# A change to a kernel

A Trainium2 kernel in raw Bass. Each change is traced through the code before it is run; then its result is given, and at the end why.

## The inputs

From the reference program:

~~~python
D_MODEL = 1024
BATCH = 1
SEQ = 256
DEPTH = 2
GRID_W = 64
CTX_LEN = 256
N_MIXERS = 4
BLOCK = 128
WINDOW = 128
WIN_HEADS = 16
WIN_KV = 4
WIN_HD = 64
AX_HEADS = 8
AX_KV = 2
AX_HD = 128
ML_HEADS = 4
ML_DK = 128
ML_DV = 256
ML_CHUNK = 128
D_FF = 2816
ROPE_THETA = 10000.0
EPS = 1e-6
NEG = -1e30
DEPTH_2 = 1
HEAD_DIM = 64
N_NSA_HEADS = 8
N_NSA_KV = 2
NSA_GROUP = N_NSA_HEADS // N_NSA_KV
N_FOX_HEADS = 8
D_NSA = N_NSA_HEADS * HEAD_DIM
D_FOX = N_FOX_HEADS * HEAD_DIM
D_MIX = D_NSA + D_FOX
D_KV = N_NSA_KV * HEAD_DIM
D_PROJ = D_NSA + 6 * D_KV + 3 * N_NSA_HEADS + 3 * D_FOX + N_FOX_HEADS
CMP_BLOCK = 32
CMP_STRIDE = 16
CMP_HIDDEN = 128
SEL_BLOCK = 64
SEL_TOPK = 16
WINDOW_2 = 512
Q_BLOCK = 128
N_EXPERTS = 32
TOP_K = 4
D_FF_2 = D_MODEL
SWIGLU_LIMIT = 7.0
SWIGLU_ALPHA = 1.702
PLE_DIM = 256
NEG_2 = -1e30
FORCED_SCORE = 1e9
_drawn_inputs = setup_inputs
def setup_inputs(seed=0):
    out = dict(first_inputs(seed))
    for name, value in second_inputs(seed + 1).items():
        if name != "x":
            out[name + "_2"] = value
    return out
def setup_inputs(seed=0):
    import zlib
    import numpy as np
    out = dict(_drawn_inputs(seed))
    spreads = {}
    factors = {'win_q_norm': 4.206,
     'win_k_norm': 3.993,
     'win_sink': 8.0,
     'pe_cmp_k_2': 3.532,
     'b_router_2': 3.022,
     'b_up_2': 8.0,
     'b_down_2': 8.0,
     'ln_ple_2': 150.082,
     'ln_f_2': 22.85}
    for name, (base, spread) in spreads.items():
        noise = np.random.default_rng([zlib.crc32(name.encode()), seed]).standard_normal(out[name].shape)
        drawn = base * np.exp(spread * noise) if base else spread * noise
        out[name] = jnp.asarray(drawn.astype(out[name].dtype))
    for name, factor in factors.items():
        out[name] = (out[name] * factor).astype(out[name].dtype)
    return out
~~~

## The kernel

This version passes the check below. Parts that the changes do not touch are left out, as marked.

~~~python
from contextlib import ExitStack
import numpy as np
import concourse.bass as bass
from concourse import mybir
F32 = mybir.dt.float32
F32R = mybir.dt.float32r
I32 = mybir.dt.int32
ALU = mybir.AluOpType
ACT = mybir.ActivationFunctionType
AX_X = mybir.AxisListType.X
P = 128
D = 1024
KC = D // P
T = 256
TT = 2 * T
# ... lines 16 to 63 left out
DENSE = dict(ada=48, qkv=6, win_out=4, up0=22, down0=11, sc_in=12, sc_out=4,
# ... lines 65 to 70 left out
ATT_GROUPS = {0: 4, 2: 5, 3: 6, 5: 7, 6: 8}
NORM_GROUPS = {1: 9, 2: 10, 3: 11}
ADA_BANK = [6 if g in NORM_GROUPS.values() else 7 for g in range(GROUPS)]
RUNS = [("ada", 0, 8), ("qkv", 2, 2), ("ada", 8, 4), ("qkv", 4, 2), ("qkv", 0, 2), ("ada", 12, 24), ("win_out", 0, 4), ("ada", 36, 4), ("up0", 0, 22),
        ("down0", 0, 11), ("ada", 40, 4), ("sc_in", 0, 12), ("sc_out", 0, 4), ("ada", 44, 4), ("up1", 0, 22), ("down1", 0, 11),
        ("w_in", 0, 11), ("cmp", 0, 2), ("w_out", 0, 4), ("moe", 0, CELLS), ("gate", 0, 4)]
def plan_weights():
# ... lines 78 to 85 left out
    for name, base, items in RUNS:
        if name in ("moe", "gate"):
            at = 0
        at += at % 2 if name == "ada" else 0
# ... lines 90 to 121 left out
def build(nc, wdense, wmoe, small_d, tab_d, tab2_d, x_d, ctx_d, p_d, wg_d, wr_d, bup_d, bdown_d, out_d):
    with ExitStack() as stack:
# ... lines 124 to 129 left out
        hT = sb("hT", [P, KC, TT])
        aT_ = sb("aT", [P, KC * TT])
        aT_at = nc.sbuf_base - KC * TT * 4
# ... lines 133 to 135 left out
        sq = sb("sq", [P, 2, TT])
        rstd = sb("rstd", [P, TT])
# ... lines 138 to 148 left out
        ps = stack.enter_context(nc.psum_tensor("ps", [P, 8, 512], F32))
# ... lines 150 to 175 left out
        ff_hi = placed("ff_hi", A_at, FC * TT)[:].rearrange("p (c t) -> p c t", c=FC)[:, :, 0:T]
        ff_lo = placed("ff_lo", A_at, FC * TT)[:].rearrange("p (c t) -> p c t", c=FC)[:, :, T:TT]
# ... lines 178 to 204 left out
        qall = A[:, 0:2048].rearrange("p (c t) -> p c t", c=8)
        kn = A[:, 4096:5120].rearrange("p (c t) -> p c t", c=2)
        kd = A[:, 5120:7168]
# ... lines 208 to 216 left out
        ff = A[:, 0:FC * TT].rearrange("p (c t) -> p c t", c=FC)
# ... lines 218 to 224 left out
        v_proj, v_ready, kd_ready = sem("v_proj"), sem("v_ready"), sem("kd_ready")
        att_s, att_l, att_nm = sem("att_s"), sem("att_l"), sem("att_nm")
# ... lines 227 to 244 left out
        def used(name, k):
            if name == "ada":
# ... lines 247 to 285 left out
        L2_spare = [[hT[:, 2, T + P * h:T + P * h + P], hT[:, h, T:TT]] for h in range(2)]
# ... lines 287 to 292 left out
        cmp_bias, cmp_L, cmp_PT = hT[:, 6, T:TT], hT[:, 7, T:TT], hT[:, 5, T:TT]
        cmp_v = hT[:, 3:5, T:TT]
# ... lines 295 to 407 left out
        def _(sp):
# ... lines 409 to 420 left out
            for name, base, items in RUNS[:RUNS.index(("w_in", 0, 11))]:
                run(name, base, items)
                if (name, base) == ("qkv", 2):
                    sp.dma_start(hT[:, :, T:TT], ctx_d).then_inc(ctx_in, 16)
# ... lines 425 to 437 left out
            sp.dma_start(hT[:, :, T:TT], wdense[PLAN["w_ple"]["source"]].rearrange("p (k n) -> p k n", k=KC)).then_inc(p_in, 16)
# ... lines 439 to 486 left out
        def _(pool):
            def dup_keys():
                for t in range(2):
                    pool.wait_ge(qk_rope, 24 + 3 * (t + 1))
                    pool.wait_ge(k_scaled, t + 1)
                    for g in range(2 * t, 2 * t + 2):
                        for half in range(2):
                            pool.tensor_copy(kd[64 * half:64 * half + 64, g * TT:(g + 1) * TT],
                                             kn[64 * (g % 2):64 * (g % 2) + 64, t, :]).then_inc(kd_ready, 1)
            def ffn(L):
                for j in range(FC):
                    pool.wait_ge(*ffn_at(L, "silu", j + 1))
                    pool.wait_ge(*ffn_at(L, "shift", j * 4 + 4))
                    pool.tensor_tensor(ff[:, j, T:TT], ffn_buf(2, j % 2), ffn_buf(1, j % 2), ALU.mult).then_inc(ffn_sem["act"], 1)
# ... lines 501 to 522 left out
            def slope_times_distance():
                pool.wait_ge(tab2_in, 16)
                for c in range(4):
                    if c >= 2:
                        pool.wait_ge(b_l, 2 * (3 * (c - 2) + 1) + 2)
                    for h in range(2):
                        head = 2 * c + h
                        pool.tensor_tensor(slopes[c % 2][:, h, :], table2("dist"), table2("slope", head, head + 1).broadcast_to([P, TT]),
# ... lines 531 to 542 left out
        def _(act):
# ... lines 544 to 591 left out
            def window_qkv():
                def ctx_square(c):
                    if c >= 4:
                        act.wait_ge(ctx_sum, c - 3)
                    act.activation(sq4[:, c % 4, :], hT[:, c, T:TT], ACT.Square).then_inc(ctx_sq, 1)
# ... lines 597 to 600 left out
                def query(t):
# ... lines 602 to 605 left out
                    act.activation(qall[:, t, :], qk_bank(t)[:, 0:T], ACT.Copy, scale=qg[:]).then_inc(q_gained, 1)
# ... lines 607 to 612 left out
                def ctx_root_():
                    act.wait_ge(ctx_sum, 8)
                    act.activation(rstd[:, T:TT], ps[:, 6, 0:T], ACT.Sqrt, bias=eps[:, 0:1]).then_inc(ctx_root, 1)
# ... lines 616 to 644 left out
                for k in range(4):
                    act.wait_ge(v_proj, 2 * (k // 2) + 2)
                    act.activation(vall[:, k, :], ps[:, 6 + k // 2, (k % 2) * 256:(k % 2 + 1) * 256], ACT.Copy).then_inc(v_ready, 1)
            def win_attention():
# ... lines 649 to 670 left out
                for c in range(10):
# ... lines 672 to 677 left out
                    if c - 1 in ATT_GROUPS:
                        ada_copy(ATT_GROUPS[c - 1])
# ... lines 680 to 682 left out
            def ffn(L):
                up, down = f"up{L}", f"down{L}"
                def rounded(j):
                    act.wait_ge(*ffn_at(L, "act", j + 1))
                    act.activation(ff_hi[:, j], ff[:, j, T:TT], ACT.Copy).then_inc(ffn_sem["act_hi"], 1)
# ... lines 688 to 728 left out
            def block2_in():
                for f in range(16):
# ... lines 731 to 738 left out
                    elif f < 4:
                        for g in range(2):
                            for half in range(2):
                                act.activation(kd2[64 * half:64 * half + 64, g, f - 2, :], src[64 * g:64 * g + 64, :],
# ... lines 743 to 812 left out
            def norm_out():
                act.wait_ge(norm_sum, 8 * 5 + 8)
                act.activation(rstd[:, T:TT], ps[:, 0, T:TT], ACT.Sqrt, bias=eps[:, 0:1], scale=2.0).then_inc(norm_root, 1)
# ... lines 816 to 888 left out
            def ple():
# ... lines 890 to 900 left out
                act.activation(rstd[:, 0:T], ps[:, 3, T:TT], ACT.Sqrt, bias=eps[:, 0:1]).then_inc(norm_root, 1)
# ... lines 902 to 945 left out
        def _(dve):
# ... lines 947 to 970 left out
            def invert(n):
                cols = slice(0, NORMS[n]["T"] * NORMS[n]["groups"])
                dve.wait_ge(norm_root, n + 1)
                dve.reciprocal(rstd[:, cols], rstd[:, cols]).then_inc(norm_inv, 1)
            def norm(n, src=None, first=None):
# ... lines 976 to 990 left out
                        dve.tensor_tensor(lo, aL[:, c, :], hi, ALU.subtract).then_inc(norm_lo, 1)
                if n == 5:
                    dve.wait_ge(root_taken, 1)
                    dve.reciprocal(rstd[:, 0:T], rstd[:, 0:T]).then_inc(nsa_inv, 1)
                    dve.wait_ge(nsa_inv, 1)
                elif n > 0:
                    invert(n)
                if n != 5:
                    dve.wait_ge(norm_inv, n + 1)
                for c in range(KC + 1):
                    if n == 5 and c == 3:
                        dve.wait_ge(norm_root, n + 1)
                        dve.reciprocal(rstd[:, T:TT], rstd[:, T:TT]).then_inc(norm_inv, 1)
                    if n == 5 and c == 4:
                        dve.wait_ge(norm_inv, n + 1)
                    if c < KC:
                        scale(c)
                    if c == 0 and first:
                        split_item(*first)
                    if c >= 1 and x["split"]:
                        split(c - 1)
            def window_qkv():
                def rope(t):
                    dst = qall[:, t, :] if t < 8 else kn[:, t - 8, 0:T]
                    b = t % 2
                    dve.wait_ge(qk_rot, t + 1)
                    if t >= 2:
                        dve.wait_ge(qk_rope, 3 * (t - 1))
                    dve.tensor_tensor(rope_tmp[:, b, :], ps[:, 4, 0:T], table("sin"), ALU.mult).then_inc(qk_rope, 1)
                    dve.tensor_tensor(dst, dst, table("cos"), ALU.mult).then_inc(qk_rope, 1)
                    dve.wait_ge(qk_rope, 3 * t + 2)
                    dve.tensor_tensor(dst, dst, rope_tmp[:, b, :], ALU.add).then_inc(qk_rope, 1)
                def ctx_scale(*chunks):
                    for c in chunks:
                        dve.scalar_tensor_tensor(out=ctx_f[:, c, :], in0=hT[:, c, T:TT], scalar=ag[:, 0, c, 1:2], in1=rstd[:, T:TT],
                                                 op0=ALU.mult, op1=ALU.mult).then_inc(ctx_scaled, 1)
                def ctx_rest(*chunks):
                    for c in chunks:
                        dve.wait_ge(ctx_rounded, c + 1)
                        dve.scalar_tensor_tensor(out=ctx_lo[:, c, :], in0=ctx_f[:, c, :], scalar=mod[:, c, 1:2], in1=ctx_hi[:, c, :].bitcast(F32),
                                                 op0=ALU.add, op1=ALU.subtract).then_inc(ctx_split, 1)
                def key(j):
                    dve.wait_ge(k_root, j + 1)
                    dve.reciprocal(rt[:, j, :], rt[:, j, :]).then_inc(k_inv, 1)
                    dve.wait_ge(k_inv, j + 1)
                    dve.scalar_tensor_tensor(out=kn[:, j, :], in0=qk_bank(8 + j), scalar=vec("k_gain"), in1=rt[:, j, :],
                                             op0=ALU.mult, op1=ALU.mult).then_inc(k_scaled, 1)
                dve.wait_ge(consts_in, 48)
                split_item("qkv", QKV_ORDER[2])
                rope(0)
                rope(1)
                rope(2)
                modulation(QKV_GROUPS[3])
                split_item("qkv", QKV_ORDER[3])
                rope(3)
                dve.wait_ge(ctx_root, 1)
                dve.reciprocal(rstd[:, T:TT], rstd[:, T:TT]).then_inc(ctx_inv, 1)
                rope(4)
                dve.wait_ge(ctx_inv, 1)
                ctx_scale(0, 1, 2)
                split_item("qkv", QKV_ORDER[4])
                rope(5)
                ctx_scale(3, 4, 5)
                ctx_rest(0, 1, 2)
                modulation(QKV_GROUPS[6])
                rope(6)
                ctx_scale(6, 7)
                ctx_rest(3, 4, 5)
                split_item("qkv", QKV_ORDER[5])
                rope(7)
                ctx_rest(6, 7)
                dve.wait_ge(q_root, 1)
                dve.reciprocal(rq, q_rt).then_inc(q_inv, 1)
                dve.tensor_scalar(nsink, vec("sink"), -1.0, None, ALU.mult).then_inc(q_inv, 1)
                dve.wait_ge(q_inv, 1)
                dve.tensor_scalar(nrq, rq, -1.0, None, ALU.mult).then_inc(q_inv, 1)
                key(0)
                key(1)
                rope(8)
                rope(9)
# ... lines 1071 to 1077 stand in the diff
                        dve.wait_ge(kd_ready, 8)
# ... lines 1079 to 1084 stand in the diff
                        for s in range(2):
                            at = 4 * c + 2 * s + b
                            ins = dve.tensor_scalar(st[:, 4 + 2 * b + s:5 + 2 * b + s], st[:, 2 * b + s:2 * b + s + 1], nrq[:, at:at + 1],
                                                    nsink[:, 2 * c + b:2 * c + b + 1], ALU.mult, ALU.min)
                        ins.then_inc(att_nm, 1)
                def sums(c):
                    st = stats[:, 32 * (c % 2):32 * (c % 2) + 32]
                    dve.wait_ge(att_e, 6 * c + 6)
                    dve.tensor_tensor(st[:, 16:20], st[:, 8:12], st[:, 12:16], ALU.add).then_inc(att_inv, 1)
                    dve.wait_ge(att_inv, 2 * c + 1)
                    dve.reciprocal(st[:, 20:24], st[:, 16:20]).then_inc(att_inv, 1)
                    dve.wait_ge(att_inv, 2 * c + 2)
                    for b in range(2):
                        for s in range(2):
                            L = winL(c, b)[:, s, :]
                            dve.tensor_scalar(L, L, st[:, 20 + 2 * b + s:21 + 2 * b + s], None, ALU.mult).then_inc(att_p, 1)
                def rest(c):
                    dve.wait_ge(norm_hi, NORMS[0]["split1"] + c + 1)
                    dve.tensor_tensor(aL_lo[:, c, :], ps[:, 6, 0:T], aL_hi[:, c, :].bitcast(F32), ALU.subtract).then_inc(norm_lo, 1)
                dve.wait_ge(q_inv, 3)
                for c in range(9):
                    if c < 8:
                        scores(c)
                    if c >= 1:
                        sums(c - 1)
                    if c >= 2:
                        rest(c - 2)
                    if c - 2 in ATT_GROUPS:
                        modulation(ATT_GROUPS[c - 2])
                split_item("win_out", 0)
                rest(7)
                split_item("win_out", 1)
            def residual(signal, Tn, gate, splits, first=0):
                for n in range(KC):
                    if n in splits:
                        split_item(*splits[n])
                    dve.wait_ge(signal, first + n + 1)
                    for s in range(Tn // T):
                        dst = hT[:, n, s * T:(s + 1) * T]
                        y = ps[:, n, s * T:(s + 1) * T]
                        dve.scalar_tensor_tensor(out=dst, in0=y, scalar=mod[:, gate + n, s:s + 1], in1=dst,
                                                 op0=ALU.mult, op1=ALU.add).then_inc(h_updated, 1)
            def first_two(n, name):
                norm(n)
                split_item(name, 1)
                modulation(NORM_GROUPS[n])
            def ffn(L, after):
                up, down = f"up{L}", f"down{L}"
                def rest(j):
                    dve.wait_ge(*ffn_at(L, "act_hi", j + 1))
                    dve.tensor_tensor(ff_lo[:, j], ff[:, j, T:TT], ff_hi[:, j].bitcast(F32), ALU.subtract).then_inc(ffn_sem["act_lo"], 1)
                split_item(up, 2)
                for j in range(FC):
                    b = j % 2
                    for s in range(2):
                        y, c = ffn_bank(j, s), ffn_buf(s, b)
                        dve.wait_ge(*ffn_at(L, "center", j * 2 + s + 1))
                        dve.scalar_tensor_tensor(out=c[:, 1:T], in0=y[:, 0:T - 1], scalar=conv(L, 0, s)[:, j:j + 1], in1=c[:, 1:T],
                                                 op0=ALU.mult, op1=ALU.add).then_inc(ffn_sem["shift"], 1)
                        dve.wait_ge(*ffn_at(L, "shift", j * 4 + 2 * s + 1))
                        dve.scalar_tensor_tensor(out=c[:, 0:T - 1], in0=y[:, 1:T], scalar=conv(L, 2, s)[:, j:j + 1], in1=c[:, 0:T - 1],
                                                 op0=ALU.mult, op1=ALU.add).then_inc(ffn_sem["shift"], 1)
                    if 0 < j < FC - 2:
                        split_item(up, j + 2)
                    if j >= FC - 2:
                        split_item(down, j + 2 - FC)
                    if j >= 1:
                        rest(j - 1)
                rest(FC - 1)
                for k in range(2, 11):
                    split_item(down, k)
                dve.wait_ge(mod_ready, modulated(NORM_GROUPS[2 * L + 1]))
                residual(ffn_sem["down"], T, 48 * L + 40, {4: (after, 0)}, KC * L)
            def short_conv():
                def rest(n):
                    dve.wait_ge(norm_hi, NORMS[2]["split1"] + n + 1)
                    dve.tensor_tensor(sc_lo[:, n, :], A[:, n * T:(n + 1) * T], sc_hi[:, n, :].bitcast(F32), ALU.subtract).then_inc(norm_lo, 1)
                for n in range(KC):
                    b = n % 2
                    for k in sc_due(n):
# ... lines 1165 to 1423 left out
            def experts(M, n_route=None):
# ... lines 1425 to 1455 left out
                rows(slice(0, 1))
# ... lines 1457 to 1527 left out
            dve.wait_ge(mod_ready, modulated(max(ATT_GROUPS.values())))
# ... lines 1529 to 1555 left out
        def _(pe):
# ... lines 1557 to 1562 left out
            def split_tile(out, name, k, half, a_hi, a_lo, signal=None):
                n, b, cols = split_count(name, k), split_buf(name, k), slice(half * P, half * P + P)
# ... lines 1565 to 1573 left out
            def first_tiles(outs, name, items, signal, turn=None):
                x = NORMS[dict(qkv=0, up0=1, sc_in=2, up1=3, w_in=4, w_out=5, gate=6)[name]]
                tiles = [(outs[2 * i + half], k, split_buf(name, k), slice(half * P, half * P + P))
                         for i, k in enumerate(items) for half in range(2)]
# ... lines 1578 to 1591 left out
            def split_tokens(outs, name, k, a_hi, a_lo, signal, first=0):
# ... lines 1593 to 1595 left out
                for s, out in enumerate(outs):
                    for c in range(KC):
                        tokens = slice((first + s) * P, (first + s + 1) * P)
# ... lines 1599 to 1602 left out
            def ada(g, between=lambda: None):
                if g:
                    pe.wait_ge(mod_ready, modulated(g - 1))
                for a in range(2):
                    pair = PLAN["ada"]["first"][GROUP * g + 2 * a:GROUP * g + 2 * a + 2]
                    for x in pair:
                        pe.wait_ge(landed[x["cell"]], x["landed"])
                    c = pair[0]["cell"]
                    w = ring[:, c * CELL:(c + 2) * CELL].rearrange("p (q k n) -> p k q n", q=2, k=KC)
                    for k in range(2):
                        for t in range(4):
                            mm = pe.matmul(ps[32 * t:32 * t + 32, ADA_BANK[g], :], conds[:, 2 * t + k, 2 - 2 * a:34 - 2 * a], w[:, 2 * t + k],
                                           start=(a == 0 and k == 0), stop=(a == 1 and k == 1))
                        if a == 0 and k == 0:
                            between()
                    mm.then_inc(ada_out, 1)
# ... lines 1619 to 1624 left out
            def first_groups():
                pe.wait_ge(conds_ready, 2)
                first_sums()
                for g in range(FIRST_GROUPS):
                    ada(g)
# ... lines 1630 to 1634 left out
            def norm(n):
# ... lines 1636 to 1641 left out
                if n in NORM_GROUPS:
                    pe.wait_ge(h_updated, NORMS[n]["ready"] - 1)
                    ada(NORM_GROUPS[n], sums)
                else:
                    sums()
            def window_qkv():
                heads = table("head_mean")[:, 0:P:HD]
                def query_sums(t):
                    pe.wait_ge(qk_sq, t + 1)
                    for s in range(2):
                        mm = pe.matmul(ps[:, 2, 4 * t + 2 * s:4 * t + 2 * s + 2], q_sq[:, t % 2, s * P:(s + 1) * P], heads, start=True, stop=True)
                    mm.then_inc(qk_ss, 1)
                def key_sums(j):
                    pe.wait_ge(qk_sq, 9 + j)
                    if j == 1:
                        pe.wait_ge(q_gained, 8)
                    pe.matmul(ps[:, (3, 1)[j], :], table("head_mean"), sq[:, j, :], start=True, stop=True).then_inc(qk_ss, 1)
                def rotate(t):
                    src = qall[:, t, :] if t < 8 else kn[:, t - 8, 0:T]
                    if t < 8:
                        pe.wait_ge(q_gained, t + 1)
                    else:
                        pe.wait_ge(k_scaled, t - 7)
                    if t >= 1:
                        pe.wait_ge(qk_rope, 3 * (t - 1) + 1)
                    pe.matmul(ps[:, 4, 0:T], table("rot"), src, start=True, stop=True).then_inc(qk_rot, 1)
                def ctx_sums(*chunks):
                    for c in chunks:
                        pe.wait_ge(ctx_sq, c + 1)
                        pe.matmul(ps[:, 6, 0:T], table("mean"), sq4[:, c % 4, :], start=(c == 0), stop=(c == KC - 1)).then_inc(ctx_sum, 1)
                def key_half(j, s):
                    bank = qk_bank(8 + j)[:, s * T:(s + 1) * T]
                    if s == 0:
                        split_tile(bank, "qkv", 0, j, aL_hi, aL_lo)
                    else:
                        pe.wait_ge(ctx_split, KC)
                        split_tile(bank, "qkv", 0, j, ctx_hi, ctx_lo, qk_proj)
                def values(s):
                    hi, lo = (aL_hi, aL_lo) if s < 2 else (ctx_hi, ctx_lo)
                    split_tokens([ps[:, 6 + s // 2, (s % 2) * 256:(s % 2) * 256 + 256]], "qkv", 1, hi, lo, v_proj, s % 2)
                def after(t):
                    query_sums(t)
                    rotate(t)
                def query(t):
                    pe.wait_ge(q_gained, {4: 1, 5: 2, 6: 3, 7: 5}[t])
                    split_tile(qk_bank(t)[:, 0:T], "qkv", 2 + t // 2, t % 2, aL_hi, aL_lo, qk_proj)
                first_tiles([qk_bank(t)[:, 0:T] for t in range(4)], "qkv", QKV_ORDER[:2], qk_proj)
                ada(QKV_GROUPS[3])
                after(0)
                query(4)
                ctx_sums(0, 1, 2, 3)
                after(1)
                after(2)
                ada_turn(QKV_GROUPS[3])
                query(5)
                after(3)
                after(4)
                ctx_sums(4, 5, 6, 7)
                query(6)
                after(5)
                ada(QKV_GROUPS[6])
                query(7)
                after(6)
                ada_turn(QKV_GROUPS[6])
                pe.wait_ge(q_gained, 7)
                key_half(0, 0)
                after(7)
                pe.wait_ge(q_gained, 8)
                key_half(1, 0)
                key_half(0, 1)
                key_half(1, 1)
                key_sums(0)
                pe.wait_ge(ctx_root, 1)
                values(0)
                key_sums(1)
                values(1)
                rotate(8)
                pe.wait_ge(mod_ready, modulated(max(QKV_GROUPS.values())))
                values(2)
                values(3)
                rotate(9)
# ... lines 1723 to 1736 stand in the diff
                            n = 4 * c + 2 * b + s
                            pe.wait_ge(att_p, n + 1)
                            if n >= 2:
                                pe.wait_ge(att_pt, n - 1)
                            for k in range(4):
                                mm = pe.transpose(ps[:, 4 + s, k * P:(k + 1) * P], winL(c, b)[:, s, k * P:(k + 1) * P], ident)
                            mm.then_inc(att_t, 1)
                def outputs(c):
                    g = c // 2
                    pe.wait_ge(att_pt, 4 * c + 4)
                    if c >= 1:
                        pe.wait_ge(norm_lo, NORMS[0]["split1"] + c)
                    for k in range(4):
                        for b in range(2):
                            mm = pe.matmul(ps[64 * b:64 * b + 64, 6, 0:T], vall[:, k, g * HD:(g + 1) * HD], winPT[b][:, k, :],
                                           start=(k == 0), stop=(k == 3))
                    mm.then_inc(att_o, 1)
                pe.wait_ge(qk_rope, 24)
# ... lines 1755 to 1760 stand in the diff
                    if c < 7:
                        scores(c + 1)
                    if c == 1:
                        pe.wait_ge(qk_rope, 30)
                        pe.wait_ge(v_ready, 4)
                    if c >= 2:
                        outputs(c - 2)
                    if c - 2 in ATT_GROUPS:
# ... lines 1769 to 1775 stand in the diff
                for n in range(KC):
                    split_tile(ps[:, n, 0:T], name, n // 2, n % 2, hi, lo, signal)
                norm(after)
            def ffn(L):
                up, down = f"up{L}", f"down{L}"
                first_tiles([ps[:, t, 0:T] for t in range(4)], up, (0, 1), ffn_sem["up"], NORM_GROUPS[2 * L + 1])
                for j in range(2, FC):
                    if j >= 3:
                        pe.wait_ge(*ffn_at(L, "shift", 4 * (j - 2)))
                    for s in range(2):
                        split_tile(ffn_bank(j, s), up, j, s, aL_hi, aL_lo, ffn_sem["up"])
                pe.wait_ge(*ffn_at(L, "shift", 4 * (FC - 2)))
                pe.wait_ge(mod_ready, modulated(NORM_GROUPS[2 * L + 1]))
                for j in range(11):
                    b = split_buf(down, j)
                    hi, lo = (w[:, b].rearrange("p k n -> p (k n)").rearrange("p (k n) -> p k n", k=2) for w in (wd_hi, wd_lo))
                    pe.wait_ge(split_hi, split_count(down, j))
                    if j < 10:
                        for group in ((2, 3, 6, 7), (4, 5, 0, 1)) if j == 0 else (range(KC),):
                            for k in range(2):
                                kk = 2 * j + k
                                pe.wait_ge(*ffn_at(L, "act_lo", kk + 1))
                                for n in group:
                                    if kk == 0 and n in (4, 0):
                                        pe.wait_ge(*ffn_at(L, "shift", 4 * (FC - 1 if n else FC)))
                                    pe.matmul(ps[:, n, 0:T], hi[:, k, n * P:(n + 1) * P], ff_hi[:, kk], start=(kk == 0), stop=False)
                                    pe.matmul(ps[:, n, 0:T], hi[:, k, n * P:(n + 1) * P], ff_lo[:, kk], start=False, stop=False)
                        pe.wait_ge(split_lo, split_count(down, j))
                        for n in range(KC):
                            for k in range(2):
                                mm = pe.matmul(ps[:, n, 0:T], lo[:, k, n * P:(n + 1) * P], ff_hi[:, 2 * j + k], start=False, stop=False)
                        mm.then_inc(ffn_sem["fed"], 1)
                    else:
                        pe.wait_ge(*ffn_at(L, "act_lo", FC))
                        pe.wait_ge(split_lo, split_count(down, j))
                        for n in range(KC):
                            for k in range(2):
                                kk, cols = 2 * j + k, slice(n * P, (n + 1) * P)
                                pe.matmul(ps[:, n, 0:T], hi[:, k, cols], ff_hi[:, kk], start=False, stop=False)
                                pe.matmul(ps[:, n, 0:T], hi[:, k, cols], ff_lo[:, kk], start=False, stop=False)
                                mm = pe.matmul(ps[:, n, 0:T], lo[:, k, cols], ff_hi[:, kk], start=False, stop=(k == 1))
                            mm.then_inc(ffn_sem["down"], 1)
                norm(2 * L + 2)
            def short_conv():
                first_tiles([ps[:, t, 0:T] for t in range(4)], "sc_in", (0, 1), sc_proj, NORM_GROUPS[2])
                for n in range(4, 24):
                    m, kind = n // 3, n % 3
                    if m >= 2 and kind == 0:
                        pe.wait_ge(sc_mix, m - 1)
                    split_tile(ps[:, 3 * (m % 2) + kind, 0:T], "sc_in", n // 2, n % 2, aL_hi, aL_lo, sc_proj)
                pe.wait_ge(sc_mix, KC)
                pe.wait_ge(mod_ready, modulated(NORM_GROUPS[2]))
                project("sc_out", sc_hi, sc_lo, NORMS[2]["split1"], sc_out, 3)
            def block2_in():
                copied = [4, 8, 12, 16] + list(range(17, 29))
                pe.wait_ge(gw_in, 32)
                first_tiles([ps[:, t, 0:T] for t in range(4)], "w_in", (0, 1), in_proj)
                f = 4
                for item in range(2, 11):
                    if item in (2, 9, 10):
                        bank = {2: 4, 9: 5, 10: 6}[item]
                        split_tokens([ps[:, bank, s * T:(s + 1) * T] for s in range(2)], "w_in", item, aL_hi, aL_lo, tm_proj)
                        continue
                    for half in range(2):
                        pe.wait_ge(in_copied, copied[f - 4])
                        split_tile(ps[:, f % 4, 0:T], "w_in", item, half, aL_hi, aL_lo, in_proj)
                        f += 1
                for s in range(2):
                    for k in range(KC):
                        mm = pe.matmul(ps[:, 7, s * NE:(s + 1) * NE], aL[:, k, s * P:(s + 1) * P], gw[:, 0, k, :],
                                       start=(k == 0), stop=(k == KC - 1))
                mm.then_inc(tm_proj, 1)
            def compress2():
                pe.wait_ge(in_copied, 28)
                for k in range(2):
                    pe.wait_ge(tm_copied, k + 1)
                    c = PLAN["cmp"]["first"][k]["cell"]
                    has_landed(pe, "cmp", k)
                    w = ring[:, c * CELL:(c + 1) * CELL].rearrange("p (l n) -> p l n", l=16)
                    pos = vec("pe_k" if k == 0 else "pe_v")
# ... lines 1856 to 1872 left out
            def attention2():
                def scores(n):
                    c, kind = kind_units[n]
                    wait(pe, b_l, 2 * n - 2)
                    if kind == 3:
                        for h in range(2):
                            for s in range(2):
# ... lines 1880 to 1884 left out
                                rows = slice(64 * h, 64 * h + 64)
                                mm = pe.matmul(out, q2[rows, c, 1, s * P:(s + 1) * P], kf2[rows, c, 0:(s + 1) * P], start=False, stop=True)
                    else:
                        for s in range(2):
                            for h in range(2):
                                rows = slice(64 * h, 64 * h + 64)
# ... lines 1891 to 1900 left out
                def outputs(n):
# ... lines 1902 to 1911 left out
                    for t in (1, 0):
                        cols = slice(P, T) if t else slice(0, T)
                        pt = slice(T, T + P) if t else slice(0, T)
# ... lines 1915 to 1925 left out
                def cmp_scores():
                    pe.wait_ge(cmp_ready, 3)
                    for s in range(2):
                        for head in range(8):
                            rows, at = slice(64 * (head % 2), 64 * (head % 2) + 64), (8 * s + head) * 16
# ... lines 1931 to 1997 left out
            def experts(M):
# ... lines 1999 to 2007 left out
                def up(j, p):
                    w = up_cells(4 * j)
                    for half in range(2):
                        pe.wait_ge(pair_landed[2 * j + half], landings + 16 * p + 16)
# ... lines 2012 to 2024 left out
                def combine(p, first=False, last=False):
                    pe.wait_ge(moe["ohT"], since(M, "ohT") + p + 1)
                    pe.wait_ge(moe["y"], since(M, "y") + p + 1)
                    for n in range(4):
                        for h in range(2):
                            rows, f = slice(h * CAP, (h + 1) * CAP), 4 * h + n
# ... lines 2031 to 2080 left out
            def ple():
                x = NORMS[6]
                def low(n):
                    k, cols = n // 2, slice(n % 2 * P, n % 2 * P + P)
# ... lines 2085 to 2088 left out
                def high(n, c):
                    k, cols = n // 2, slice(n % 2 * P, n % 2 * P + P)
# ... lines 2091 to 2099 left out
                pe.matmul(ps[:, 3, T:TT], table("mean"), norm6_acc, start=True, stop=True).then_inc(norm_sum, 8)
# ... lines 2101 to 2126 left out
            pe.wait_ge(mod_ready, modulated(max(ATT_GROUPS.values())))
# ... lines 2128 to 2156 left out
def _tables():
# ... lines 2158 to 2171 left out
    band = np.zeros((P, 2, TT), np.float32)
# ... lines 2173 to 2262 left out
~~~

## The check

Each version is built for the chip and then run in the instruction-level simulator with its race detector on. The run must end, and the outputs must be finite and agree with the reference within bounds. A version can fail by a data race, a semaphore race, a deadlock, NaN or inf, wrong values, a read of memory that it has not written, or a refusal by the build. The simulator fills memory that was never written with NaN and refuses most reads of bytes that still belong to an earlier tile.

## Change 1, to the kernel above

~~~diff
--- before.py
+++ after.py
@@ -1071,7 +1071,6 @@
             def win_attention():
                 def scores(c):
                     st = stats[:, 32 * (c % 2):32 * (c % 2) + 32]
-                    dve.wait_ge(att_s, c + 1)
                     if c >= 3:
                         dve.wait_ge(att_t, 4 * (c - 2))
                     if c == 2:
@@ -1079,6 +1078,7 @@
                     for b in range(2):
                         dve.memset(st[:, 30:31], 0.0)
                         for s in range(2):
+                            dve.wait_ge(att_s, 4 * c + 2 * b + s + 1)
                             dve.tensor_tensor_reduce(winL(c, b)[:, s, :], ps[:, 2 * b + s, :], table("band", s * TT, (s + 1) * TT), 1.0, -3e38,
                                                      ALU.add, ALU.max, st[:, 2 * b + s:2 * b + s + 1]).then_inc(att_l, 1)
                         dve.wait_ge(att_l, 4 * c + 2 * b + 2)
@@ -1723,14 +1723,13 @@
             def win_attention():
                 def scores(c):
                     g = c // 2
-                    if c >= 1:
-                        pe.wait_ge(att_l, 4 * c)
-                    for s in range(2):
-                        for b in range(2):
-                            half = slice(64 * b, 64 * b + 64)
-                            mm = pe.matmul(ps[:, 2 * b + s, :], qall[half, c, s * P:(s + 1) * P], kd[half, g * TT:(g + 1) * TT],
-                                           start=True, stop=True)
-                    mm.then_inc(att_s, 1)
+                    for b in range(2):
+                        half = slice(64 * b, 64 * b + 64)
+                        for s in range(2):
+                            if c >= 1:
+                                pe.wait_ge(att_l, 4 * (c - 1) + 2 * b + s + 1)
+                            pe.matmul(ps[:, 2 * b + s, :], qall[half, c, s * P:(s + 1) * P], kd[half, g * TT:(g + 1) * TT],
+                                      start=True, stop=True).then_inc(att_s, 1)
                 def transposes(c):
                     for b in range(2):
                         for s in range(2):
@@ -1755,6 +1754,7 @@
                 pe.wait_ge(kd_ready, 4)
                 pe.wait_ge(k_scaled, 2)
                 scores(0)
+                ada(ATT_GROUPS[0])
                 for c in range(10):
                     if c == 3:
                         pe.wait_ge(kd_ready, 8)
@@ -1769,7 +1769,7 @@
                         ada_turn(ATT_GROUPS[c - 2])
                     if 1 <= c < 9:
                         transposes(c - 1)
-                    if c - 1 in ATT_GROUPS:
+                    if c > 1 and c - 1 in ATT_GROUPS:
                         ada(ATT_GROUPS[c - 1])
             def project(name, hi, lo, split0, signal, after):
                 pe.wait_ge(norm_lo, split0 + KC)
~~~

### Trace

1. Hunks in order.
 - DVE `scores(c)`: drops `dve.wait_ge(att_s, c + 1)` at the top.
 - DVE, inner loop: adds `dve.wait_ge(att_s, 4 * c + 2 * b + s + 1)` before each reduce of PSUM bank `2 * b + s`.
 - PE `scores(c)`: loops become b outer, s inner; the single `att_l >= 4 * c` wait becomes one per bank; each matmul increments `att_s`.
 - PE `win_attention`: adds `ada(ATT_GROUPS[0])` right after `scores(0)`. That is group 4, using `ps[:, ADA_BANK[4], :]`, `ring`, `conds`, `mod_ready`, `landed`, `ada_out`.
 - PE loop tail: `if c > 1 and c - 1 in ATT_GROUPS`, which drops the old `ada(4)` at c = 1.

2. Counting of `att_s`. For c = 0 the PE order is (b,s) = (0,0), (0,1), (1,0), (1,1), and the increments give 1, 2, 3, 4. DVE waits 1, 2, 3, 4 in the same order. For c = 3 DVE waits 13, 14, 15, 16; PE has issued 12 earlier matmuls, so these are exactly its next four. For c = 7 the last value is 32. The Trainium skill's TensorE page states that matmuls start and complete in program order, so a count names one matmul. This closes, as far as the printed users of `att_s` go; ACT lines 649 to 670 are left out and could in principle use it.

3. Counting of `att_l`. Each reduce increments it once, in the order b then s, so reduce (c, b, s) brings it to `4c + 2b + s + 1`. PE before matmul (c, b, s) waits `4 * (c - 1) + 2 * b + s + 1`, which is the reduce of the same bank one trip earlier. For c = 1, bank 0: waits 1. For c = 1, bank 3: waits 4. For c = 7, bank 2: waits 27, the reduce (6,1,0). Each bank is therefore read before it is overwritten. Does any other reader of banks 0 to 3 exist in this phase? The printed transposes write banks 4 and 5, and outputs write bank 6. The reuse is ordered.

4. Could the finer handshake make a cycle? PE issues scores(c + 1) after scores(c), and its `att_l` waits need only reduces of c. DVE's reduces of c need scores(c). DVE at c >= 3 also waits `att_t >= 4 * (c - 2)`; for c = 3 that is 4, the transposes of unit 0. PE issues `transposes(c - 1)` in trip c = 1, just after scores(2). So they precede scores(3), and `scores(3)` is issued in trip 2. No cycle appears.

5. What runs before the reduce now that the top wait is gone? `dve.memset(st[:, 30:31], 0.0)` may run before the matmul finishes. It touches only `stats` column 30, for which no reader is printed, and it does not touch PSUM. `winL` is written only by the reduce, still behind an `att_s` wait. At c = 0 that wait still stands behind PE's `kd_ready >= 4` and `k_scaled >= 2`. This closes on the printed lines.

6. Operand legality. The matmul is the old one with a different loop order: output bank `2 * b + s`, row half 64·b. The matmuls of the first row half go to banks 0 and 1 and those of the second to banks 2 and 3, so the two halves never share a bank. Each bank is a complete start/stop group. Nothing here is newly illegal.

7. Now the moved `ada(4)`. `ATT_GROUPS = {0: 4, 2: 5, ...}`, so the group is 4. `NORM_GROUPS` values are 9, 10, 11, so `ADA_BANK[4]` is 7. Its matmuls write all four quadrants, `ps[32 * t:32 * t + 32, 7, :]`, with `start=(a == 0 and k == 0)`; the whole of bank 7 is overwritten.

8. Who holds bank 7 at that time? PE `values(2)` and `values(3)` write `ps[:, 6 + s // 2, ...]`, which is bank 7 for s = 2 and 3: columns 0..255 and 256..511. They are the value projections of the context tokens. ACT reads them: `act.wait_ge(v_proj, 2 * (k // 2) + 2)`, then `act.activation(vall[:, k, :], ps[:, 6 + k // 2, ...]).then_inc(v_ready, 1)`. For k = 2 and 3 it waits `v_proj >= 4` and reads bank 7, bringing `v_ready` to 3 and 4.

9. Which wait orders PE's new write after those ACT reads? PE's wait on those reads is `pe.wait_ge(v_ready, 4)`, under `if c == 1`. Formerly `ada(4)` sat at the end of trip c = 1, after that wait. It now sits before the loop, ahead of trip 0. The question is whether another wait supplies the same order.

10. The waits PE passes between `values(3)` and the new `ada(4)`:
 - `rotate(9)`: `k_scaled >= 2` and `qk_rope >= 25`, both from DVE.
 - `qk_rope >= 24`, DVE again.
 - `kd_ready >= 4`, from Pool. Its first four copies need `qk_rope >= 27` and `k_scaled >= 1`. The value 27 is the end of `rope(8)`, which needs `qk_rot >= 9`, the result of `rotate(8)`. PE issues `rotate(8)` before `values(2)`.
 - `k_scaled >= 2`: `key(1)` on DVE, after `k_root >= 2`. `key(1)` precedes `rope(8)` on DVE, and `rotate(8)` itself waits `k_scaled >= 1`; none of this comes from the value copies.
 - `scores(0)`: no `att_l` wait at c = 0.
 None of these depends on the ACT copies of k = 2 and 3, which can only begin once `values(3)` is done.

11. The waits within `ada(4)`. `mod_ready >= modulated(3)`: group 3 was handled in the projection phase, and PE already waited `modulated(max(QKV_GROUPS.values()))` before `values(2)`. If that maximum is 3, as the run list suggests (items 0 to 15 are groups 0 to 3), it is met before bank 7 was even filled. `landed[...]` is a DMA arrival for ring cells; the ring release rules are partly left out, but the printed run list puts these cells in the "ada 12, 24" run ahead of `win_out`, and no printed line ties a cell release to `v_ready`. Could `k_root` be issued by ACT after the copies? The copies wait `v_proj >= 4`, which needs `values(3)`, which follows `rotate(8)`, which needs `k_scaled >= 1`. Key 0 at least must precede them. Key 1 is reached through DVE's in-order `key(0)`, `key(1)`, `rope(8)`, and the copies are the last thing in ACT's `window_qkv`. So the suspicion does not close.

12. Consequence. On PE, `values(3)`, `rotate(9)`, four score matmuls and then group 4 follow without a check on ACT. ACT may still be reading bank 7 for k = 2 or 3, or may not have started. The read of `ps[:, 7, ...]` and the write by `ada(4)` touch the same bytes with no order between them. The Trainium skill's PSUM page also makes a simultaneous TensorE write and ScalarE read of one bank and quadrant a collision, so this is a hazard even apart from the values lost.

13. The rest of the ada chain, briefly. Group 4 is still computed once: the c = 1 call is suppressed, c = 3, 4, 6, 7 still issue groups 5 to 8. `ada_turn(4)` at c = 2 and ACT's `ada_copy(4)` at trip 1 come later than before relative to the matmuls, so `ada_out` counts keep their order and no deadlock follows.

14. Weighing. The finer score handshake counts correctly. The moved `ada(4)` overwrites bank 7 before `v_ready >= 4` is awaited, and no printed wait replaces it. With the race detector on, an unordered PE write against the ACT reads should be reported before any wrong value is compared. The forecast is a data race on PSUM bank 7; an unseen wait path through `landed` is the main doubt.

Verdict before the run: it fails with a data race (chance of passing: 5 in 100).

### Result

The version failed with a data race.

~~~text
PsumBankConflict: PSUM bank conflict (core 0): PE WRITE(ps) and the earlier Activation READ(ps) both use PSUM bank 7, partitions 0-31, and nothing orders them: the earlier instruction is Activation instruction #74 and engine PE is only synchronized with Activation instructions through #70.
Prior Instruction I-1059 : ACT Activation wait:S[v_proj]>=4 out=[dt.float32@A_set+7936:[[11264, 128], [1, 256]]] in=[dt.float32@ps_set+3840:[[4096, 128], [1, 256]], 0, 1, 0] func=ActivationFunctionType.Copy  update:S[v_ready]++1
Current Instruction I-5596 :  PE Matmult wait:S[weights_landed5]>=64 out=[dt.float32@ps_set+3584:[[4096, 32], [1, 512]]] in=[dt.float32@ring_set+8192:[[24576, 128], [2048, 2], [1, 256]], dt.float32@W_set+2050:[[3072, 128], [1, 32]]] start_tensor_calc=True stop_tensor_calc=False tile_size=(128, 32) tile_position=(0, 0) 
~~~

## Trying a fix

Steps 8 to 10 found this. The earlier read is I-1059, the k = 3 copy of bank 7 that updates `v_ready`; PE I-5596, group 4's start matmul, is synchronized only through Activation #70, not #74. The moved call needs `v_ready >= 4` first.

~~~diff
--- before.py
+++ after.py
@@ -1755,4 +1755,5 @@
                 pe.wait_ge(k_scaled, 2)
                 scores(0)
+                pe.wait_ge(v_ready, 4)
                 ada(ATT_GROUPS[0])
                 for c in range(10):
~~~

The fourth `v_ready` increment comes from the k = 3 copy, so the wait covers both reads of bank 7. Those copies need only `v_proj >= 4`, which `values(3)` supplies earlier on PE, so no cycle is visible. Group 4 stays ahead of the loop, and `scores(0)` stays ahead of the wait. The remaining risk is a fault hidden by the first one, in the finer `att_s` handshake or in left-out lines around group 4. Chance of passing: 90 in 100.

The patched version passed the check.

The pass confirms that one wait ahead of group 4 suffices for the check; the patched version was not run on a chip. The patch cures the fault and keeps the early call and the finer handshake. It gives up any overlap of group 4, and of the PE work queued behind it, with the value copies. On the printed lines, calling `ada(ATT_GROUPS[0])` after `scores(1)`, behind the same wait, would order the same accesses (not run). The later `pe.wait_ge(v_ready, 4)` is now redundant.

## Why change 1 failed

Before the change, `ada(4)` stood at the end of trip c = 1, behind `pe.wait_ge(v_ready, 4)`, and that wait protected bank 7. The rule comes from the Trainium skill's PSUM page: a TensorE write that meets a ScalarE read in one bank and quadrant raises `PSUM_COLLISION` and spoils the read. Apart from that rule, an overwrite that lands before a copy loses its values. A chip would be harmed whenever the timing lets group 4 write bank 7 before the last of the two copies has ended (not run).

The trace in hindsight. The forecast was right, and steps 8 to 10 decided it.

Two details of step 5 are false. The first is "It touches only `stats` column 30". `st` starts at `32 * (c % 2)`, so the memset touches column 62 for odd c. The second is "`winL` is written only by the reduce": `sums` also writes it in place, with `dve.tensor_scalar(L, L, ...)`. That write is on DVE behind `att_e` and the change leaves it alone, so the conclusion there is unaffected.

Step 11 rested on left-out lines: the highest value of `QKV_GROUPS` and the ring's release rules. The failing run settles its doubt about a path through `landed`: the reported matmult itself waited on a weight landing, and that gave no order. The finer `att_s` and `att_l` counts of steps 2 and 3 stayed in the patched version, which passed.

To carry over. When an instruction is issued earlier on its queue, list every semaphore wait it jumps over, and check which access to its operands, its output or its PSUM bank each of those waits covered, and whether another wait still covers it.
